# A change to a kernel

A Trainium2 kernel in raw Bass. Each change is traced through the code before it is run; then its result is given, and at the end why.

## The inputs

From the reference program:

~~~python
D_MODEL = 1024
BATCH = 1
SEQ = 256
DEPTH = 2
HEAD_DIM = 64
D_MIX = D_MODEL
A_WIDTH = D_MIX // 4
A_GROUPS = A_WIDTH // HEAD_DIM
CHUNK = 128
B_WIDTH = D_MIX // 2
B_HEADS = B_WIDTH // HEAD_DIM
DILATED_PATTERNS = ((128, 1), (512, 4), (2048, 16))
C_WIDTH = D_MIX - A_WIDTH - B_WIDTH
C_HEADS = C_WIDTH // HEAD_DIM
RET_CHUNK = 128
ROPE_BASE = 10000.0
IN_COLS = 2 * A_WIDTH + 3 * B_WIDTH + 4 * C_WIDTH
N_GROUPS = 4
EXPERTS_PER_GROUP = 4
N_EXPERTS = N_GROUPS * EXPERTS_PER_GROUP
TOP_K_INNER = 2
EXPERT_HIDDEN = D_MODEL // 2
EPS = 1e-6
kernel_name = 'hybrid_gmlp_dilated_retention_hmoe'
_drawn_inputs = setup_inputs
def setup_inputs(seed: int = 0) -> dict:
    key = jax.random.key(seed)
    ks = jax.random.split(key, 20)
    L, D = DEPTH, D_MODEL
    def nrm(k, shape, scale):
        return scale * jax.random.normal(k, shape, jnp.float32)
    return {
        'x': nrm(ks[0], (BATCH, SEQ, D), 1.0),
        'norm1': 1.0 + nrm(ks[1], (L, D), 0.05),
        'w_in': nrm(ks[2], (L, D, IN_COLS), D ** -0.5),
        'a_ln_g': 1.0 + nrm(ks[3], (L, A_WIDTH), 0.05),
        'a_ln_b': nrm(ks[4], (L, A_WIDTH), 0.02),
        'a_ws': nrm(ks[5], (L, A_GROUPS, CHUNK, CHUNK), CHUNK ** -0.5),
        'a_bs': 1.0 + nrm(ks[6], (L, A_GROUPS, CHUNK), 0.1),
        'ret_gn': 1.0 + nrm(ks[7], (L, C_WIDTH), 0.05),
        'w_out': nrm(ks[8], (L, D_MIX, D), D_MIX ** -0.5),
        'norm2': 1.0 + nrm(ks[9], (L, D), 0.05),
        'router_g': nrm(ks[10], (L, D, N_GROUPS), D ** -0.5),
        'router_gb': nrm(ks[11], (L, N_GROUPS), 0.01),
        'router_e': nrm(ks[12], (L, D, N_EXPERTS), D ** -0.5),
        'router_eb': nrm(ks[13], (L, N_EXPERTS), 0.01),
        'w_gate': nrm(ks[14], (L, N_EXPERTS, D, EXPERT_HIDDEN), D ** -0.5),
        'w_up': nrm(ks[15], (L, N_EXPERTS, D, EXPERT_HIDDEN), D ** -0.5),
        'w_down': nrm(ks[16], (L, N_EXPERTS, EXPERT_HIDDEN, D), EXPERT_HIDDEN ** -0.5),
        'final_norm': 1.0 + nrm(ks[17], (D,), 0.05),
    }
def setup_inputs(seed=0):
    import zlib
    import numpy as np
    out = dict(_drawn_inputs(seed))
    spreads = {}
    factors = {'a_ln_b': 4.402, 'router_gb': 2.902}
    for name, (base, spread) in spreads.items():
        noise = np.random.default_rng([zlib.crc32(name.encode()), seed]).standard_normal(out[name].shape)
        drawn = base * np.exp(spread * noise) if base else spread * noise
        out[name] = jnp.asarray(drawn.astype(out[name].dtype))
    for name, factor in factors.items():
        out[name] = (out[name] * factor).astype(out[name].dtype)
    return out
~~~

## The kernel

This version passes the check below. Parts that the changes do not touch are left out, as marked.

~~~python
import numpy as np
import concourse.bass as bass
from concourse import mybir
from contextlib import ExitStack
F32 = mybir.dt.float32
F32R = mybir.dt.float32r
I32 = mybir.dt.int32
ALU = mybir.AluOpType
ACT = mybir.ActivationFunctionType
AX = mybir.AxisListType
P = 128
D = 1024
SEQ = 256
DEPTH = 2
T = SEQ // P
DC = D // P
HD = 64
COLS = 512
HID = D // 2
HC = HID // P
A_W, B_W, C_W = D // 4, D // 2, D // 4
GROUPS, PER_GROUP = 4, 4
EXPERTS = GROUPS * PER_GROUP
PAIRS = EXPERTS // 2
SLOTS = P // 2
ROUTE = GROUPS + EXPERTS
EPS = 1e-6
NEG = -1e30
ROOT_MAGIC = float(0x5f3759df)
CONST_PARTS = [("ident", P), ("ones", P), ("logc", 3 * P), ("decay", 4 * 2 * P), ("cos", SEQ), ("sin", SEQ), ("swap", P),
# ... lines 31 to 35 left out
CONST_COLS = _n
CONST_FIRST = 2 * P
def constant_table():
    c = np.zeros((P, CONST_COLS), np.float32)
    def put(name, v):
        a, b = CONST_AT[name]
        c[:, a:b] = v.reshape(P, b - a)
    i = np.arange(P)
    put("ident", np.eye(P))
    def logc(t, s):
        d = t[:, None] - s[None, :]
        n = ((d >= 0) & (d <= 128)) * 1.0 + ((d >= 0) & (d % 4 == 0)) + ((d >= 0) & (d % 16 == 0))
        return np.where(n > 0, np.log(np.maximum(n, 1)), NEG)
# ... lines 49 to 66 left out
    put("slot", np.tile(1 + np.arange(SLOTS), (P, 1)))
    put("prio", np.tile(EXPERTS - np.arange(EXPERTS), (P, 1)))
# ... lines 69 to 71 left out
    def __init__(self, sem, turn, start=0):
        self.sem, self.turn, self.start = sem, turn, start
    def at(self, i, k):
        return i * self.turn + (k + self.start)
def hybrid_trunk(nc, x_in, norm1, w_in, a_ln_g, a_ln_b, a_ws, a_bs, ret_gn, w_out, norm2, router_g, router_gb,
                 router_e, router_eb, w_gate, w_up, w_down, final_norm, table, out):
    ctx = ExitStack()
    with ctx:
        ctx.enter_context(nc.allow_non_contiguous_dma("small parameters"))
        def sb(name, shape, dt=F32):
            return ctx.enter_context(nc.sbuf_tensor(name, shape, dt))
        def signal(name, turn, start=0):
            return Signal(ctx.enter_context(nc.semaphore(name)), turn, start)
        def settle(eng):
            eng.sem_inc(settled.sem)
        def over(name, shape, offset):
            return nc.alloc_sbuf_tensor_at(name, shape, F32R, offset=offset)
# ... lines 89 to 95 left out
        down_w = sb("down_w", [P, 2, HC, D])
        down_at = nc.sbuf_base - 4 * 2 * HC * D
        piece_lo = [over(f"piece_lo{s}", [P, DC, COLS], down_at + 4 * s * DC * COLS) for s in range(2)]
        piece = [down_w[:, s].rearrange("p c n -> p (c n)").rearrange("p (c n) -> p c n", c=DC) for s in range(2)]
# ... lines 100 to 106 left out
        at = 0
        def shared(cols):
            nonlocal at
            at += cols
            return gate_b[:, at - cols:at]
# ... lines 112 to 150 left out
        fullest = sb("fullest", [P, 1])
        more = sb("more", [P, 3])
        more_sum = sb("more_sum", [P, 1])
        last_f = sb("last_f", [P, 1])
        items = sb("items", [P, 2], I32)
# ... lines 156 to 163 left out
        psum = ctx.enter_context(nc.psum_tensor("psum", [P, 8, 512], F32))
        def C(name):
            a, b = CONST_AT[name]
            return const[:, a:b]
# ... lines 168 to 198 left out
        assigned, ranked, items_ready = signal("assigned", 1), signal("ranked", 2), signal("items_ready", 1)
# ... lines 200 to 210 left out
        VSTEPS, VITEM, GSTEPS = 107, 3, 4
# ... lines 212 to 220 left out
        BQ, BK, ZA, CQK, CVG, BV = range(6)
        PIECE_BANK = (0, 2, 0, 2, 0, 0)
        PIECE_AFTER = {ZA: BQ + 1, CQK: BK + 1, CVG: ZA + 1, BV: CVG + 1}
        PIECE_COL = {BQ: 2 * A_W, BK: 2 * A_W + B_W, CQK: 2 * A_W + 3 * B_W, ZA: 0, BV: 2 * A_W + 2 * B_W,
                     CVG: 2 * A_W + 3 * B_W + 2 * C_W}
        SPLIT = {ZA: 0, CVG: 1, BV: 2, 6: 3, 7: 4}
        HI_BUFFER = {ZA: 0, CVG: 0, BV: 1, 6: 0, 7: 1}
        HI_AFTER = {CVG: ZA + 1, BV: CQK + 1, 6: CVG + 1, 7: BV + 1}
        def part_of(k):
            t, b = k // 2, k % 2
            return slice(None), slice(4 * b, 4 * b + 4), slice(t * P, (t + 1) * P)
        block = ctx.enter_context(nc.Block())
        @block.sync
        def _(sp):
            sp.dma_start(x[:], x_in.rearrange("b (t p) d -> p (b t) d", p=P)).then_inc(x_loaded.sem, 16)
            sp.wait_ge(range_zeroed.sem, 1)
            with sp.Fori(0, DEPTH) as l:
                first = sp.value_load(items[0:1, 1:2], min_val=0, max_val=4 * PAIRS * DEPTH)
                def load_piece(j, src):
                    s = j % 2
                    if j < 2:
                        sp.wait_ge(downed.sem, downed.at(first, 0))
                    else:
                        sp.wait_ge(projected.sem, projected.at(l, j - 1))
                    settle(sp)
                    sp.dma_start(piece[s], src).then_inc(piece_loaded[s].sem, 16)
                def load_halves(dst, src, loaded, used, g, q, back=0, halves=(0, 1), experts=(0, 1)):
                    for b in halves:
# ... lines 249 to 273 left out
                for n in range(2):
# ... lines 275 to 277 left out
                    load_halves(gate_w[1], gate_d, gate_loaded[1], None, None, l * PAIRS + 1, experts=(1 - n,))
                sp.wait_ge(items_ready.sem, items_ready.at(l, 1))
                settle(sp)
                last = sp.value_load(items[0:1, 1:2], min_val=PAIRS, max_val=4 * PAIRS * DEPTH)
                def pair(g):
                    return sp.snap((g & (PAIRS - 1)) + l * PAIRS)
                def load_next(g, q, back=0):
                    load_halves(up_w, up_d, up_loaded, upped, g, q, back)
                    load_halves(down_w, down_d, down_loaded, downed, g, q, back)
                def load_gate(g, o, q, halves, back=0):
                    load_halves(gate_w[o], gate_d, gate_loaded[o], gated, g, q, back, halves)
# ... lines 289 to 308 left out
        def _(pool):
            def load_mix_params(l):
                row = lambda a: a[bass.ds(l, 1), :]
                pool.dma_start(gain1[:], norm1[bass.ds(l, 1)].rearrange("l (p c) -> (l p) c", c=DC)).then_inc(gain1_loaded.sem, 16)
                pool.dma_start(ws[:], a_ws[bass.ds(l, 1)].rearrange("l g t s -> (l t) g s")).then_inc(ws_loaded.sem, 16)
                for dst, src in [
                        (bs[:], a_bs[bass.ds(l, 1)].rearrange("l g t -> (l t) g")),
                        (ln_g[:], row(a_ln_g).to_broadcast([P, A_W])),
                        (ln_b[:], row(a_ln_b).to_broadcast([P, A_W])),
                        (gn_g[:], row(ret_gn).to_broadcast([P, C_W]))]:
                    pool.dma_start(dst, src).then_inc(mix_params_loaded.sem, 16)
            load_mix_params(0)
            with pool.Fori(0, DEPTH) as l:
                step = [0]
                def link(ins):
                    step[0] += 1
                    ins.then_inc(g_step.sem, 1)
                    pool.wait_ge(g_step.sem, g_step.at(l, step[0]))
# ... lines 327 to 369 left out
                ins.then_inc(tokens_ready.sem, 1)
                load_mix_params(pool.snap((l + 1) & (DEPTH - 1)))
                assert step[0] == GSTEPS, ("GSTEPS", step[0])
            pool.wait_ge(summed.sem, DEPTH + 1)
            pool.wait_ge(mix_params_loaded.sem, 16 * 4 * (DEPTH + 1))
            pool.wait_ge(gain1_loaded.sem, 16 * (DEPTH + 1))
            pool.wait_ge(ws_loaded.sem, 16 * (DEPTH + 1))
            pool.dma_start(za.rearrange("p t n -> p (t n)"),
                           final_norm.rearrange("(a n) -> a n", a=1).to_broadcast([P, D])).then_inc(final_loaded.sem, 16)
        @block.scalar
        def _(act):
            act.dma_start(const[:, 0:CONST_FIRST], table[:, 0:CONST_FIRST]).then_inc(ident_loaded.sem, 16)
            def square(t, dst):
                act.activation(dst[:], x[:, t, :], ACT.Square, accum_out=sumsq[:, t:t + 1]).then_inc(squared.sem, 1)
# ... lines 384 to 386 left out
            act.dma_start(const[:, CONST_FIRST:], table[:, CONST_FIRST:]).then_inc(const_loaded.sem, 16)
            with act.Fori(0, DEPTH) as l:
                def copy_turned(bank, count):
                    t, b = bank // 2, bank % 2
                    act.wait_ge(turned.sem, turned.at(l, count))
                    act.activation(hT[:, 4 * b:4 * b + 4, t * P:(t + 1) * P], psum[:, 4 + bank, :].rearrange("p (c t) -> p c t", c=4),
                                   ACT.Copy).then_inc(turn_copied_a.sem, 1)
                def split_hi(j):
                    act.wait_ge(piece_loaded[j % 2].sem, piece_loaded[j % 2].at(l, 16 * (j // 2 + 1)))
                    if j in HI_AFTER:
                        act.wait_ge(projected.sem, projected.at(l, HI_AFTER[j]))
                    for b in range(2):
                        act.activation(piece_hi[HI_BUFFER[j]][:, 4 * b:4 * b + 4, :], piece[j % 2][:, 4 * b:4 * b + 4, :],
                                       ACT.Copy).then_inc(piece_hi_ready.sem, 1)
                def copy_piece(j, dst):
                    act.wait_ge(projected.sem, projected.at(l, j + 1))
                    act.activation(dst, psum[:, PIECE_BANK[j], :], ACT.Copy).then_inc(proj_copied_a.sem, 1)
                def exps(k):
                    act.wait_ge(masked.sem, masked.at(l, k + 1))
                    for j in range(4):
                        act.activation(scores[:, j, 0:P], scores[:, j, 0:P], ACT.Exp, bias=nmax[:, k, j:j + 1],
                                       accum_out=denom[:, k, j:j + 1])
                        ins = act.activation(scores[:, j, P:3 * P], scores[:, j, P:3 * P], ACT.Exp,
                                             bias=nmax[:, k, 4 + j:5 + j], accum_out=denom[:, k, 4 + j:5 + j])
                    ins.then_inc(exped.sem, 1)
                def copy_probs(k):
                    act.wait_ge(probs_turned.sem, probs_turned.at(l, k + 1))
                    for b in (0, 2):
                        ins = act.activation(probsT[:, k, b].rearrange("p j t -> p (j t)"), psum[:, 4 + b, :], ACT.Copy)
                    ins.then_inc(probs_copied_a.sem, 1)
# ... lines 417 to 424 left out
                act.wait_ge(gelu_arg.sem, gelu_arg.at(l, 1))
                act.activation(work1[:], work0[:], ACT.Exp, scale=-2.0 * float(np.sqrt(2.0 / np.pi))).then_inc(gelu_exp.sem, 1)
                split_hi(CVG)
                copy_piece(CQK, qkc[:, 0:2, :].rearrange("p c t -> p (c t)"))
# ... lines 429 to 451 left out
                def copy_pick(n, o):
                    act.wait_ge(pick_turned.sem, pick_turned.at(n, 1))
                    act.activation(pickT[:, o].rearrange("p t n -> p (t n)"), psum[:, 6, 0:SEQ], ACT.Copy).then_inc(pickT_ready.sem, 1)
                act.wait_ge(items_ready.sem, items_ready.at(l, 1))
                settle(act)
                first = act.value_load(items[0:1, 0:1], min_val=0, max_val=4 * PAIRS * DEPTH)
                last = act.value_load(items[0:1, 1:2], min_val=PAIRS, max_val=4 * PAIRS * DEPTH)
                copy_pick(first + l, 0)
                def item(g, o):
                    act.wait_ge(gated.sem, gated.at(g, 2))
                    act.activation(sig, psum[:, 0, :], ACT.Exp, scale=-1.0).then_inc(gate_exp.sem, 1)
                    act.wait_ge(he_turned.sem, he_turned.at(g, 1))
                    act.activation(heT.rearrange("p c n -> p (c n)"), psum[:, 0, :], ACT.Copy).then_inc(heT_ready.sem, 1)
                    copy_pick(g + l + 1, 1 - o)
                    for n in range(2):
                        act.wait_ge(downed.sem, downed.at(g, n + 1))
                        act.activation(y[:, n * COLS:(n + 1) * COLS], psum[:, 2 + n, :], ACT.Copy).then_inc(y_ready.sem, 1)
                with act.Fori(first, last, 2) as g0:
                    for o in range(2):
                        item(act.snap(g0 + o), o)
                act.wait_ge(x_added.sem, x_added.at(last, -1))
                square(0, work0)
        @block.tensor
        def _(pe):
            for used in (gated, upped, downed):
                for _ in range(used.start):
                    pe.nop().then_inc(used.sem, 1)
            ident = C("ident")
            pe.wait_ge(ident_loaded.sem, 16)
            pe.wait_ge(x_loaded.sem, 16)
            pe.wait_ge(range_zeroed.sem, 1)
            with pe.Fori(0, DEPTH) as l:
                prev = pe.value_load(items[0:1, 1:2], min_val=0, max_val=4 * PAIRS * DEPTH)
                def turn(src, t):
                    for b in range(2):
                        for c in range(4 * b, 4 * b + 4):
                            ins = pe.transpose(psum[:, 4 + 2 * t + b, (c % 4) * P:(c % 4 + 1) * P], src[:, t, c::DC], ident)
                        ins.then_inc(turned.sem, 1)
                def keep_warm(n, bank):
                    for _ in range(n):
                        pe.matmul(psum[:, bank, :], ident, C("decay")[:, 0:COLS], start=True, stop=True)
                def piece_arrived(j):
                    pe.wait_ge(piece_loaded[j % 2].sem, piece_loaded[j % 2].at(l, 16 * (j // 2 + 1)))
                def three_products(j, o, t, wait=False):
                    w = piece_hi[HI_BUFFER[j]], piece_lo[j % 2]
                    parts = ((0, 0), (1, 0), (0, 1))
                    for c in range(DC):
                        if wait and c % 4 == 0:
                            if j == 6:
                                pe.wait_ge(piece6_split.sem, piece6_split.at(l, c // 4 + 1))
                            else:
                                pe.wait_ge(piece_split.sem, piece_split.at(l, 2 * min(SPLIT[j], 3) + c // 4 + 1))
                        for n, (a, b) in enumerate(parts):
                            ins = pe.matmul(o, hT_parts[a][:, c, t * P:(t + 1) * P], w[b][:, c, :], start=(c == 0 and n == 0),
                                            stop=(c == DC - 1 and n == len(parts) - 1))
                    return ins
                def project(j, between=None):
                    w, bank = piece[j % 2], PIECE_BANK[j]
                    piece_arrived(j)
                    if j in PIECE_AFTER:
                        pe.wait_ge(proj_copied_a.sem, proj_copied_a.at(l, PIECE_AFTER[j]))
                        pe.wait_ge(proj_copied_d.sem, proj_copied_d.at(l, PIECE_AFTER[j]))
                    if j in (BQ, BK, CQK):
                        for m in range(4):
                            o = psum[:, bank + m // 2, (m % 2) * SEQ:(m % 2 + 1) * SEQ]
                            for c in range(DC):
                                if j == BQ and m == 0:
                                    pe.wait_ge(turn_copied_d.sem, turn_copied_d.at(l, c + 1))
                                ins = pe.matmul(o, w[:, c, m * P:(m + 1) * P], hT[:, c, :], start=(c == 0), stop=(c == DC - 1))
                            if m == 3:
                                ins.then_inc(projected.sem, 1)
                    else:
                        pe.wait_ge(hT_split.sem, hT_split.at(l, 1))
                        for t in range(T):
                            if t == 1 and between is not None:
                                between()
                            ins = three_products(j, psum[:, bank + t, :], t, wait=(t == 0))
                        ins.then_inc(projected.sem, 1)
                def score(k):
# ... lines 531 to 536 left out
                    for j in range(4):
                        q, kk = qkb[rows, j, :], qkb[rows, 4 + j, :]
                        pe.matmul(psum[:, 4, j * P:(j + 1) * P], q[:, 0:P], kk[:, 0:P], start=True, stop=True)
                        ins = pe.matmul(psum[:, 5 + j // 2, (j % 2) * SEQ:(j % 2 + 1) * SEQ], q[:, P:SEQ], kk,
                                        start=True, stop=True)
                    ins.then_inc(scored.sem, 1)
                def turn_probs(k):
                    pe.wait_ge(exped.sem, exped.at(l, k + 1))
                    for b in range(3):
                        for j in range(4):
                            ins = pe.transpose(psum[:, 4 + b, j * P:(j + 1) * P], scores[:, j, b * P:(b + 1) * P], ident)
                    ins.then_inc(probs_turned.sem, 1)
                def attend(k, bank):
                    pe.wait_ge(probs_copied_a.sem, probs_copied_a.at(l, k + 1))
                    pe.wait_ge(probs_copied_d.sem, probs_copied_d.at(l, k + 1))
                    for j in range(4):
                        cols = slice((2 * j + k) * HD, (2 * j + k + 1) * HD)
                        pe.matmul(psum[:, bank, j * HD:(j + 1) * HD], probsT[:, k, 0, j], vb[:, 0, cols], start=True, stop=True)
                        o = psum[:, bank, (4 + j) * HD:(5 + j) * HD]
                        pe.matmul(o, probsT[:, k, 1, j], vb[:, 0, cols], start=True, stop=False)
                        ins = pe.matmul(o, probsT[:, k, 2, j], vb[:, 1, cols], start=False, stop=True)
                    ins.then_inc(attended.sem, 1)
                def retain():
                    pe.wait_ge(decayed.sem, decayed.at(l, 1))
                    for j in range(4):
                        v = slice(j * HD, (j + 1) * HD)
                        pe.matmul(psum[:, 2, j * HD:(j + 1) * HD], scores[:, j, 0:P], vgc[:, 0, v], start=True, stop=True)
                        o = psum[:, 2, (4 + j) * HD:(5 + j) * HD]
                        pe.matmul(o, scores[:, j, P:2 * P], vgc[:, 0, v], start=True, stop=False)
                        ins = pe.matmul(o, scores[:, j, 2 * P:3 * P], vgc[:, 1, v], start=False, stop=True)
                    ins.then_inc(retained.sem, 1)
                for t in range(T):
                    pe.wait_ge(x_added.sem, x_added.at(prev, t - 1))
                    turn(x, t)
                pe.wait_ge(spread_ready.sem, spread_ready.at(l, 1))
                pe.matmul(psum[:, 3, 0:SEQ], C("ones"), spread, start=True, stop=True).then_inc(rstd_spread.sem, 1)
                project(BQ)
                pe.wait_ge(const_loaded.sem, 16)
                pe.wait_ge(ws_loaded.sem, ws_loaded.at(l, 16))
                for g in range(4):
                    ins = pe.transpose(psum[:, 7, g * P:(g + 1) * P], ws[:, g, :], ident)
                ins.then_inc(ws_turned.sem, 1)
                project(BK)
                score(0)
                project(ZA)
                turn_probs(0)
                project(CQK)
                score(1)
                pe.wait_ge(proj_copied_a.sem, proj_copied_a.at(l, CQK + 1))
                pe.wait_ge(proj_copied_d.sem, proj_copied_d.at(l, CQK + 1))
                for n in range(2):
                    ins = pe.matmul(psum[:, 2 + n, :], C("swap"), qkc[:, 2 * n:2 * n + 2, :].rearrange("p c t -> p (c t)"),
                                    start=True, stop=True)
                ins.then_inc(swapped.sem, 1)
                project(CVG)
                turn_probs(1)
                pe.wait_ge(ws_masked.sem, ws_masked.at(l, 1))
                pe.wait_ge(rotated.sem, rotated.at(l, 1))
                for c in range(2):
                    if c == 1:
                        pe.wait_ge(probs_copied_a.sem, probs_copied_a.at(l, 2))
                    for tile in range(2):
                        for j in range(2):
                            rows = slice(HD * j, HD * (j + 1))
                            q, kk = rot[rows, c, :], rot[rows, 2 + c, :]
                            bank = (2, 3, 6, 7)[2 * c + j]
                            ins = pe.matmul(psum[:, bank, 0:SEQ] if tile == 0 else psum[:, bank, SEQ:SEQ + P],
                                            kk[:, tile * P:(tile + 1) * P], q[:, tile * P:], start=True, stop=True)
                ins.then_inc(inner_ready.sem, 1)
                project(BV, retain)
                pe.wait_ge(vn_ready.sem, vn_ready.at(l, 1))
                for t in range(T):
                    for g in range(4):
                        ins = pe.matmul(psum[:, 3, t * A_W + g * HD:t * A_W + (g + 1) * HD], wsT[:, g, :],
                                        za[:, t, A_W + g * HD:A_W + (g + 1) * HD], start=True, stop=True)
                ins.then_inc(spatial_done.sem, 1)
                pe.wait_ge(proj_copied_a.sem, proj_copied_a.at(l, BV + 2))
                attend(0, 4)
                attend(1, 5)
                pe.wait_ge(attn_stored.sem, attn_stored.at(l, 2))
                for t in range(T):
                    turn(h, t)
                for n in range(2):
                    for t in range(T):
                        pe.wait_ge(turn_copied_d.sem, turn_copied_d.at(l, DC + 2 * t + 2))
                        three_products(6 + n, psum[:, 2 * t + n, :], t, wait=(t == 0)).then_inc(out_done.sem, 1)
                for t in range(T):
                    pe.wait_ge(x_mixed.sem, x_mixed.at(l, t + 1))
                    turn(x, t)
                pe.wait_ge(rw_scaled.sem, rw_scaled.at(l, 1))
                for t in range(T):
                    pe.wait_ge(turn_copied_a.sem, turn_copied_a.at(l, 2 + 2 * t))
                    for c in range(DC):
                        ins = pe.matmul(psum[:, 0, t * ROUTE:(t + 1) * ROUTE], hT[:, c, t * P:(t + 1) * P], rw[:, c, :],
                                        start=(c == 0), stop=(c == DC - 1))
                ins.then_inc(routed.sem, 1)
                keep_warm(5, 3)
                pe.wait_ge(assigned.sem, assigned.at(l, 1))
                asg = r["assign"]
                pe.matmul(psum[:, 1, 0:32], C("before"), asg[:].rearrange("p t e -> p (t e)"), start=True, stop=False)
                pe.matmul(psum[:, 1, 16:32], C("ones"), asg[:, 0, :], start=False, stop=True).then_inc(ranked.sem, 1)
                pe.matmul(psum[:, 2, 0:EXPERTS], C("ones"), asg[:, 0, :], start=True, stop=False)
                pe.matmul(psum[:, 2, 0:EXPERTS], C("ones"), asg[:, 1, :], start=False, stop=True).then_inc(ranked.sem, 1)
                pe.wait_ge(tokens_ready.sem, tokens_ready.at(l, 1))
                def gather(n, o, b):
                    for c in range(4 * b, 4 * b + 4):
                        for t in range(T):
                            ins = pe.matmul(psum[:, 4 + b, (c % 4) * P:(c % 4 + 1) * P], h[:, t, c::DC],
                                            pick[:, o, t].rearrange("p e s -> p (e s)"), start=(t == 0), stop=(t == T - 1))
                    ins.then_inc(gathered.sem, 1)
                def turn_pick(n, o):
                    pe.wait_ge(picked.sem, picked.at(n, 2))
                    for t in range(T):
                        ins = pe.transpose(psum[:, 6, t * P:(t + 1) * P], pickw[:, o, t].rearrange("p e s -> p (e s)"), ident)
                    ins.then_inc(pick_turned.sem, 1)
                def item(g, u, o):
                    for bank, w, loaded, turn_of, done in ((0, gate_w[o], gate_loaded[o], u, gated), (1, up_w, up_loaded, g, upped)):
                        for c in range(DC):
                            if c % 4 == 0:
                                if bank == 0:
                                    pe.wait_ge(xT_ready.sem, xT_ready.at(g + l, c // 4 + 1))
                                pe.wait_ge(loaded[c // 4].sem, loaded[c // 4].at(turn_of, loaded[0].turn))
                            for e in range(2):
                                ins = pe.matmul(psum[e * SLOTS:(e + 1) * SLOTS, bank, :], xT[:, o, c, e * SLOTS:(e + 1) * SLOTS],
                                                w[:, e, c, :], start=(c == 0), stop=(c == DC - 1))
                            if c % 4 == 3:
                                ins.then_inc(done.sem, 1)
                    n = g + l + 1
                    pe.wait_ge(picked.sem, picked.at(n, 1))
                    gather(n, 1 - o, 0)
                    pe.wait_ge(he_ready.sem, he_ready.at(g, 1))
                    for c in range(HC):
                        ins = pe.transpose(psum[:, 0, c * P:(c + 1) * P], he[:, c::HC], ident)
                    ins.then_inc(he_turned.sem, 1)
                    gather(n, 1 - o, 1)
                    pe.wait_ge(x_added.sem, x_added.at(g, 0))
                    turn_pick(n, 1 - o)
                    pe.wait_ge(heT_ready.sem, heT_ready.at(g, 1))
                    for n2 in range(2):
                        pe.wait_ge(down_loaded[n2].sem, down_loaded[n2].at(g, 32))
                        for c in range(HC):
                            for e in range(2):
                                ins = pe.matmul(psum[e * SLOTS:(e + 1) * SLOTS, 2 + n2, :], heT[:, c, e * SLOTS:(e + 1) * SLOTS],
                                                down_w[:, e, c, n2 * COLS:(n2 + 1) * COLS], start=(c == 0), stop=(c == HC - 1))
                        ins.then_inc(downed.sem, 1)
                    pe.wait_ge(pickT_ready.sem, pickT_ready.at(n, 1))
                    for n2 in range(2):
                        pe.wait_ge(y_ready.sem, y_ready.at(g, n2 + 1))
                        for t in range(T):
                            pe.wait_ge(x_added.sem, x_added.at(g, 2 * n2 + t - 1))
                            pe.matmul(psum[:, 6 + t, :], pickT[:, o, t, :], y[:, n2 * COLS:(n2 + 1) * COLS],
                                      start=True, stop=True).then_inc(scattered.sem, 1)
                pe.wait_ge(picked.sem, picked.at(prev + l, 1))
                gather(None, 0, 0)
                gather(None, 0, 1)
                turn_pick(prev + l, 0)
                pe.wait_ge(items_ready.sem, items_ready.at(l, 1))
                settle(pe)
                first = pe.value_load(items[0:1, 0:1], min_val=0, max_val=4 * PAIRS * DEPTH)
                last = pe.value_load(items[0:1, 1:2], min_val=PAIRS, max_val=4 * PAIRS * DEPTH)
                with pe.Fori(first, last, 2) as g0:
                    u = pe.snap(g0 >> 1)
                    item(g0, u, 0)
                    item(pe.snap(g0 + 1), u, 1)
        @block.vector
        def _(dve):
            V = nc.vector
            def inverse_roots(m, link):
                link(V.tensor_scalar(half_bits[:, 0:m], meansq[:, 0:m].bitcast(I32), 1, None, ALU.logical_shift_right))
                link(V.tensor_scalar(guess_bits[:, 0:m], half_bits[:, 0:m], -1.0, ROOT_MAGIC, ALU.mult, ALU.add))
                y0 = guess_bits[:, 0:m].bitcast(F32)
                for n in range(3):
                    link(V.scalar_tensor_tensor(newton[:, 0:m], y0, -0.5, meansq[:, 0:m], ALU.mult, ALU.mult))
                    link(V.tensor_tensor(newton[:, 0:m], newton[:, 0:m], y0, ALU.mult))
                    ins = V.scalar_tensor_tensor(rstd[:, 0:m], newton[:, 0:m], 1.5, y0, ALU.add, ALU.mult)
                    if n < 2:
                        link(ins)
                    y0 = rstd[:, 0:m]
                return ins
            V.memset(last_f[:], 0.0).then_inc(v_item.sem, 1)
            V.memset(items[:], 0).then_inc(range_zeroed.sem, 1)
            for k in range(x_added.start):
                V.memset(more[:, k:k + 1], 0.0).then_inc(x_added.sem, 1)
            def square():
                V.tensor_tensor_reduce(out=h[:, 1, :], in0=x[:, 1, :], in1=x[:, 1, :], scale=1.0, scalar=0.0,
                                       op0=ALU.mult, op1=ALU.add, accum_out=sumsq[:, 1:2]).then_inc(summed.sem, 1)
# ... lines 723 to 726 left out
            with dve.Fori(0, DEPTH) as l:
                step = [0]
                def link(ins):
                    step[0] += 1
                    ins.then_inc(v_step.sem, 1)
                    dve.wait_ge(v_step.sem, v_step.at(l, step[0]))
                def split_lo(j, b):
                    part = slice(None), slice(4 * b, 4 * b + 4)
                    dve.wait_ge(piece_hi_ready.sem, piece_hi_ready.at(l, 2 * SPLIT[j] + b + 1))
                    V.tensor_tensor(piece_lo[j % 2][part], piece[j % 2][part], piece_hi[HI_BUFFER[j]][part].bitcast(F32),
                                    ALU.subtract).then_inc(piece_split.sem, 1)
                def copy_piece(j, dst):
                    dve.wait_ge(projected.sem, projected.at(l, j + 1))
                    V.tensor_copy(dst, psum[:, PIECE_BANK[j] + 1, :]).then_inc(proj_copied_d.sem, 1)
                def mask(k):
# ... lines 742 to 747 left out
                    for b in range(2):
                        link(V.scalar_tensor_tensor(scores[:, 2 * b:2 * b + 2, P:3 * P],
                                                    psum[:, 5 + b, :].rearrange("p (j s) -> p j s", j=2), HD ** -0.5,
                                                    logc[:, P:3 * P].unsqueeze(1).to_broadcast([P, 2, SEQ]), ALU.mult, ALU.add))
                    link(V.tensor_reduce(nmax[:, k, 0:4], scores[:, :, 0:P], AX.X, ALU.max, negate=True))
                    V.tensor_reduce(nmax[:, k, 4:8], scores[:, :, P:3 * P], AX.X, ALU.max, negate=True).then_inc(masked.sem, 1)
                def copy_probs(k):
                    dve.wait_ge(probs_turned.sem, probs_turned.at(l, k + 1))
                    V.tensor_copy(probsT[:, k, 1].rearrange("p j t -> p (j t)"), psum[:, 5, :]).then_inc(probs_copied_d.sem, 1)
                def store_attention(k, bank):
                    link(V.reciprocal(rdenom[:, k, :], denom[:, k, :]))
                    dve.wait_ge(attended.sem, attended.at(l, k + 1))
                    dst = h[:, :, A_W:A_W + B_W].rearrange("p t (j e d) -> p t j e d", e=2, d=HD)[:, :, :, k, :]
                    V.tensor_tensor(dst, psum[:, bank, :].rearrange("p (t j d) -> p t j d", t=T, j=4),
                                    rdenom[:, k, :].rearrange("p (t j) -> p t j", t=T).unsqueeze(3).to_broadcast([P, T, 4, HD]),
                                    ALU.mult).then_inc(attn_stored.sem, 1)
                def pick_next(n, col, o, between=None):
                    def plink(k, ins):
                        ins.then_inc(v_pick.sem, 1)
                        dve.wait_ge(v_pick.sem, v_pick.at(n, k))
                    cols = slice(0, 2) if isinstance(col, int) else bass.ds(col, 2)
                    for t in range(T):
                        ins = V.tensor_tensor(pick[:, o, t], C("slot").unsqueeze(1).to_broadcast([P, 2, SLOTS]),
                                              r["rank"][:, t, cols].unsqueeze(2).to_broadcast([P, 2, SLOTS]), ALU.is_equal)
                        if t == 0:
                            plink(1, ins)
                    ins.then_inc(picked.sem, 1)
                    dve.wait_ge(picked.sem, picked.at(n, 1))
                    if between is not None:
                        between()
                    for t in range(T):
                        ins = V.tensor_tensor(pickw[:, o, t], pick[:, o, t],
                                              r["cw"][:, t, cols].unsqueeze(2).to_broadcast([P, 2, SLOTS]), ALU.mult)
                        if t == 0:
                            plink(2, ins)
                    ins.then_inc(picked.sem, 1)
                    rk = r["rank"][:, :, cols]
                    plink(3, V.tensor_scalar(rk, rk, -float(SLOTS), None, ALU.add))
                def copy_tokens(n, o):
                    for b in range(2):
                        dve.wait_ge(gathered.sem, gathered.at(n, b + 1))
                        V.tensor_tensor(xT[:, o, 4 * b:4 * b + 4, :], psum[:, 4 + b, :].rearrange("p (c s) -> p c s", c=4),
                                        gain2[:, 4 * b:4 * b + 4].unsqueeze(2).to_broadcast([P, 4, P]), ALU.mult).then_inc(xT_ready.sem, 1)
# ... lines 791 to 793 left out
                link(inverse_roots(T, link))
                V.tensor_tensor(spread.rearrange("p (t q) -> p t q", t=T), C("ident").unsqueeze(1).to_broadcast([P, T, P]),
                                rstd[:, 0:T].unsqueeze(2).to_broadcast([P, T, P]), ALU.mult).then_inc(spread_ready.sem, 1)
                dve.wait_ge(gain1_loaded.sem, gain1_loaded.at(l, 16))
# ... lines 798 to 800 left out
                for c in range(DC):
# ... lines 802 to 805 left out
                    ins.then_inc(turn_copied_d.sem, 1)
                prev = dve.value_load(items[0:1, 1:2], min_val=0, max_val=4 * PAIRS * DEPTH)
                dve.wait_ge(const_loaded.sem, 16)
                dve.wait_ge(hT_hi_ready.sem, hT_hi_ready.at(l, 1))
# ... lines 810 to 853 left out
                dve.wait_ge(probs_turned.sem, probs_turned.at(l, 2))
                dec = C("decay").rearrange("p (j t) -> p j t", j=4)
                for j, bank in ((0, 2), (2, 6)):
                    link(V.tensor_tensor(scores[:, j:j + 2, 0:SEQ], psum[:, bank:bank + 2, 0:SEQ], dec[:, j:j + 2, :], ALU.mult))
                    ins = V.tensor_tensor(scores[:, j:j + 2, SEQ:SEQ + P], psum[:, bank:bank + 2, SEQ:SEQ + P],
                                          dec[:, j:j + 2, 0:P], ALU.mult)
                    if j == 0:
# ... lines 861 to 868 left out
                sq = work1[:, 512:1024].rearrange("p (k d) -> p k d", d=HD)
                link(V.tensor_reduce(gsum[:], o, AX.X, ALU.add))
                link(V.tensor_scalar(gsum[:], gsum[:], 1.0 / HD, None, ALU.mult))
                link(V.tensor_tensor(cen, o, gsum[:].unsqueeze(2).to_broadcast([P, 8, HD]), ALU.subtract))
                link(V.tensor_tensor(sq, cen, cen, ALU.mult))
                link(V.tensor_reduce(gsum[:], sq, AX.X, ALU.add))
                link(V.tensor_scalar(meansq[:], gsum[:], 1.0 / HD, EPS, ALU.mult, ALU.add))
                link(inverse_roots(8, link))
# ... lines 877 to 893 left out
                for n in range(2):
                    for t in range(T):
                        dve.wait_ge(out_done.sem, out_done.at(l, n * T + t + 1))
                        xs = x[:, t, n * COLS:(n + 1) * COLS]
                        ins = V.tensor_tensor(xs, psum[:, 2 * t + n, :], xs, ALU.add)
                        if n == 0:
# ... lines 900 to 907 left out
                R = {k: t[:] for k, t in r.items()}
                def both(op):
                    op(0)
                    link(op(1))
                both(lambda t: V.scalar_tensor_tensor(r["logit"][:, t, :], psum[:, 0, t * ROUTE:(t + 1) * ROUTE], rstd[:, t:t + 1],
                                                      rb[:], ALU.mult, ALU.add))
                gl = r["logit"][:, :, 0:GROUPS]
                link(V.tensor_reduce(R["gmax"], gl, AX.X, ALU.max))
                V.tensor_tensor(R["gsh"], gl, r["gmax"][:].to_broadcast([P, T, 4]), ALU.subtract)
                both(lambda t: V.scalar_tensor_tensor(r["geq"][:, t, :], r["logit"][:, t, 0:GROUPS], r["gmax"][:, t, :],
                                                      C("prio")[:, 0:GROUPS], ALU.is_equal, ALU.mult))
                link(V.tensor_reduce(R["gp"], R["geq"], AX.X, ALU.max))
                link(V.tensor_tensor(R["goh"], R["geq"], r["gp"][:].to_broadcast([P, T, 4]), ALU.is_equal))
                link(V.tensor_scalar(R["gpen"], R["goh"], -NEG, NEG, ALU.mult, ALU.add))
# ... lines 922 to 924 left out
                for m, eq, pr, oh, sel in (("m1", "eq1", "p1", "oh1", "sel"), ("m2", "eq2", "p2", "oh2", "sel2")):
                    if sel == "sel2":
                        link(V.scalar_tensor_tensor(R["sel2"], R["oh1"], 3 * NEG, R["sel"], ALU.mult, ALU.add))
                    link(V.tensor_reduce(R[m], R[sel], AX.X, ALU.max))
                    both(lambda t: V.scalar_tensor_tensor(r[eq][:, t, :], r[sel][:, t, :], r[m][:, t, :], C("prio"),
                                                          ALU.is_equal, ALU.mult))
                    link(V.tensor_reduce(R[pr], R[eq], AX.X, ALU.max))
                    link(V.tensor_tensor(R[oh], R[eq], r[pr][:].to_broadcast([P, T, EXPERTS]), ALU.is_equal))
                V.tensor_tensor(R["assign"], R["oh1"], R["oh2"], ALU.add).then_inc(assigned.sem, 1)
                V.tensor_tensor(R["d"], R["m2"], R["m1"], ALU.subtract).then_inc(route_args.sem, 1)
                dve.wait_ge(assigned.sem, assigned.at(l, 1))
                dve.wait_ge(ranked.sem, ranked.at(l, 1))
                link(V.scalar_tensor_tensor(R["rank"], psum[:, 1, 0:32].rearrange("p (t e) -> p t e", t=T), 1.0, R["assign"],
                                            ALU.add, ALU.mult))
                def combine_weights():
                    dve.wait_ge(route_exps.sem, route_exps.at(l, 1))
                    V.tensor_scalar(R["e1"], R["e"], 1.0, None, ALU.add)
                    link(V.tensor_reduce(R["gsum"], R["gexp"], AX.X, ALU.add))
                    V.reciprocal(R["gw"], R["gsum"])
                    link(V.reciprocal(R["w1"], R["e1"]))
                    link(V.tensor_tensor(R["w1"], R["w1"], R["gw"], ALU.mult))
                    V.tensor_tensor(R["cw"], R["oh1"], r["w1"][:].to_broadcast([P, T, EXPERTS]), ALU.mult)
                    link(V.tensor_tensor(R["w2"], R["w1"], R["e"], ALU.mult))
                    link(V.tensor_tensor(R["t1"], R["oh2"], r["w2"][:].to_broadcast([P, T, EXPERTS]), ALU.mult))
                    link(V.tensor_tensor(R["cw"], R["cw"], R["t1"], ALU.add))
                pick_next(prev + l, 0, 0, combine_weights)
                dve.wait_ge(ranked.sem, ranked.at(l, 2))
                link(V.tensor_reduce(fullest[:], psum[:, 2, 0:EXPERTS], AX.X, ALU.max))
                V.tensor_copy(items[:, 0:1], last_f[:])
                for k in range(3):
                    ins = V.tensor_scalar(more[:, k:k + 1], fullest[:], SLOTS * (k + 1) + 0.5, float(PAIRS), ALU.is_gt, ALU.mult)
                link(ins)
                link(V.tensor_reduce(more_sum[:], more[:], AX.X, ALU.add))
                link(V.scalar_tensor_tensor(last_f[:], last_f[:], float(PAIRS), more_sum[:], ALU.add, ALU.add))
                V.tensor_copy(items[:, 1:2], last_f[:]).then_inc(items_ready.sem, 1)
                assert step[0] == VSTEPS, ("VSTEPS", step[0])
                dve.wait_ge(items_ready.sem, items_ready.at(l, 1))
                settle(dve)
                first = dve.value_load(items[0:1, 0:1], min_val=0, max_val=4 * PAIRS * DEPTH)
                last = dve.value_load(items[0:1, 1:2], min_val=PAIRS, max_val=4 * PAIRS * DEPTH)
                copy_tokens(first + l, 0)
                def item(g, o):
                    istep = [0]
                    def ilink(ins):
                        istep[0] += 1
                        ins.then_inc(v_item.sem, 1)
                        dve.wait_ge(v_item.sem, v_item.at(g, istep[0] + 1))
                    pick_next(g + l + 1, dve.snap(((g + 1) & (PAIRS - 1)) * 2), 1 - o)
                    dve.wait_ge(gate_exp.sem, gate_exp.at(g, 1))
                    ilink(V.tensor_scalar(sig, sig, 1.0, None, ALU.add))
                    ilink(V.reciprocal(sig, sig))
                    ilink(V.tensor_tensor(sig, sig, psum[:, 0, :], ALU.mult))
                    dve.wait_ge(upped.sem, upped.at(g, 2))
                    V.tensor_tensor(he, sig, psum[:, 1, :], ALU.mult).then_inc(he_ready.sem, 1)
                    copy_tokens(g + l + 1, 1 - o)
                    for n in range(2):
                        for t in range(T):
                            k = 2 * n + t
                            dve.wait_ge(scattered.sem, scattered.at(g, k + 1))
                            xs = x[:, t, n * COLS:(n + 1) * COLS]
                            V.tensor_tensor(xs, psum[:, 6 + t, :], xs, ALU.add).then_inc(x_added.sem, 1)
                    dve.wait_ge(x_added.sem, x_added.at(g, 4))
                    assert istep[0] == VITEM, ("VITEM", istep[0])
                with dve.Fori(first, last, 2) as g0:
                    for o in range(2):
                        item(dve.snap(g0 + o), o)
                square()
            step = [0]
            def link(ins):
                step[0] += 1
                ins.then_inc(v_last.sem, 1)
                dve.wait_ge(v_last.sem, step[0])
            dve.wait_ge(squared.sem, squared.at(DEPTH, 1))
            dve.wait_ge(summed.sem, summed.at(DEPTH, 1))
            link(V.tensor_scalar(meansq[:, 0:T], sumsq[:], 1.0 / D, EPS, ALU.mult, ALU.add))
            link(inverse_roots(T, link))
            dve.wait_ge(final_loaded.sem, 16)
            for t in range(T):
                V.scalar_tensor_tensor(h[:, t, :], x[:, t, :], rstd[:, t:t + 1], za.rearrange("p t n -> p (t n)"),
                                       ALU.mult, ALU.mult).then_inc(out_ready.sem, 1)
NAMES = ["x", "norm1", "w_in", "a_ln_g", "a_ln_b", "a_ws", "a_bs", "ret_gn", "w_out", "norm2", "router_g", "router_gb",
         "router_e", "router_eb", "w_gate", "w_up", "w_down", "final_norm"]
def kernel(**inputs):
    import concourse.bacc as bacc
    from concourse.bass_utils import run_bass_kernel_spmd as run
    nc = bacc.Bacc("TRN2", target_bir_lowering=False, num_devices=1)
    arrays, args = {}, []
    for name in NAMES:
        a = np.ascontiguousarray(inputs[name])
        arrays[f"in_{name}"] = a
        args.append(nc.dram_tensor(f"in_{name}", a.shape, mybir.dt.from_np(a.dtype), kind="ExternalInput").ap())
    arrays["table"] = constant_table()
    args.append(nc.dram_tensor("table", (P, CONST_COLS), F32, kind="ExternalInput").ap())
    args.append(nc.dram_tensor("out", (1, SEQ, D), F32, kind="ExternalOutput").ap())
# ... lines 1019 to 1021 left out
~~~

## The check

Each version is built for the chip and then run in the instruction-level simulator with its race detector on. The run must end, and the outputs must be finite and agree with the reference within bounds. A version can fail by a data race, a semaphore race, a deadlock, NaN or inf, wrong values, a read of memory that it has not written, or a refusal by the build. The simulator fills memory that was never written with NaN and refuses most reads of bytes that still belong to an earlier tile.

## Change 1, to the kernel above

~~~diff
--- before.py
+++ after.py
@@ -489,7 +489,7 @@
                         ins.then_inc(turned.sem, 1)
                 def keep_warm(n, bank):
                     for _ in range(n):
-                        pe.matmul(psum[:, bank, :], ident, C("decay")[:, 0:COLS], start=True, stop=True)
+                        pe.matmul(psum[:, bank, :], ident, piece[0][:, 0, :], start=True, stop=True)
                 def piece_arrived(j):
                     pe.wait_ge(piece_loaded[j % 2].sem, piece_loaded[j % 2].at(l, 16 * (j // 2 + 1)))
                 def three_products(j, o, t, wait=False):
@@ -568,8 +568,10 @@
                 for t in range(T):
                     pe.wait_ge(x_added.sem, x_added.at(prev, t - 1))
                     turn(x, t)
+                keep_warm(2, 0)
                 pe.wait_ge(spread_ready.sem, spread_ready.at(l, 1))
                 pe.matmul(psum[:, 3, 0:SEQ], C("ones"), spread, start=True, stop=True).then_inc(rstd_spread.sem, 1)
+                keep_warm(1, 0)
                 project(BQ)
                 pe.wait_ge(const_loaded.sem, 16)
                 pe.wait_ge(ws_loaded.sem, ws_loaded.at(l, 16))
@@ -630,7 +632,7 @@
                         ins = pe.matmul(psum[:, 0, t * ROUTE:(t + 1) * ROUTE], hT[:, c, t * P:(t + 1) * P], rw[:, c, :],
                                         start=(c == 0), stop=(c == DC - 1))
                 ins.then_inc(routed.sem, 1)
-                keep_warm(5, 3)
+                keep_warm(3, 3)
                 pe.wait_ge(assigned.sem, assigned.at(l, 1))
                 asg = r["assign"]
                 pe.matmul(psum[:, 1, 0:32], C("before"), asg[:].rearrange("p t e -> p (t e)"), start=True, stop=False)
@@ -689,12 +691,11 @@
                 pe.wait_ge(picked.sem, picked.at(prev + l, 1))
                 gather(None, 0, 0)
                 gather(None, 0, 1)
-                turn_pick(prev + l, 0)
                 pe.wait_ge(items_ready.sem, items_ready.at(l, 1))
                 settle(pe)
-                first = pe.value_load(items[0:1, 0:1], min_val=0, max_val=4 * PAIRS * DEPTH)
                 last = pe.value_load(items[0:1, 1:2], min_val=PAIRS, max_val=4 * PAIRS * DEPTH)
-                with pe.Fori(first, last, 2) as g0:
+                turn_pick(prev + l, 0)
+                with pe.Fori(prev, last, 2) as g0:
                     u = pe.snap(g0 >> 1)
                     item(g0, u, 0)
                     item(pe.snap(g0 + 1), u, 1)
@@ -947,22 +948,25 @@
                     link(V.tensor_tensor(R["w2"], R["w1"], R["e"], ALU.mult))
                     link(V.tensor_tensor(R["t1"], R["oh2"], r["w2"][:].to_broadcast([P, T, EXPERTS]), ALU.mult))
                     link(V.tensor_tensor(R["cw"], R["cw"], R["t1"], ALU.add))
-                pick_next(prev + l, 0, 0, combine_weights)
-                dve.wait_ge(ranked.sem, ranked.at(l, 2))
-                link(V.tensor_reduce(fullest[:], psum[:, 2, 0:EXPERTS], AX.X, ALU.max))
-                V.tensor_copy(items[:, 0:1], last_f[:])
-                for k in range(3):
-                    ins = V.tensor_scalar(more[:, k:k + 1], fullest[:], SLOTS * (k + 1) + 0.5, float(PAIRS), ALU.is_gt, ALU.mult)
-                link(ins)
-                link(V.tensor_reduce(more_sum[:], more[:], AX.X, ALU.add))
-                link(V.scalar_tensor_tensor(last_f[:], last_f[:], float(PAIRS), more_sum[:], ALU.add, ALU.add))
-                V.tensor_copy(items[:, 1:2], last_f[:]).then_inc(items_ready.sem, 1)
+                def count_items():
+                    dve.wait_ge(ranked.sem, ranked.at(l, 2))
+                    link(V.tensor_reduce(fullest[:], psum[:, 2, 0:EXPERTS], AX.X, ALU.max))
+                    V.tensor_copy(items[:, 0:1], last_f[:])
+                    for k in range(3):
+                        ins = V.tensor_scalar(more[:, k:k + 1], fullest[:], SLOTS * (k + 1) + 0.5, float(PAIRS), ALU.is_gt, ALU.mult)
+                    link(ins)
+                    link(V.tensor_reduce(more_sum[:], more[:], AX.X, ALU.add))
+                    link(V.scalar_tensor_tensor(last_f[:], last_f[:], float(PAIRS), more_sum[:], ALU.add, ALU.add))
+                    V.tensor_copy(items[:, 1:2], last_f[:]).then_inc(items_ready.sem, 1)
+                def after_pick():
+                    count_items()
+                    combine_weights()
+                pick_next(prev + l, 0, 0, after_pick)
                 assert step[0] == VSTEPS, ("VSTEPS", step[0])
+                copy_tokens(prev + l, 0)
                 dve.wait_ge(items_ready.sem, items_ready.at(l, 1))
                 settle(dve)
-                first = dve.value_load(items[0:1, 0:1], min_val=0, max_val=4 * PAIRS * DEPTH)
                 last = dve.value_load(items[0:1, 1:2], min_val=PAIRS, max_val=4 * PAIRS * DEPTH)
-                copy_tokens(first + l, 0)
                 def item(g, o):
                     istep = [0]
                     def ilink(ins):
@@ -985,7 +989,7 @@
                             V.tensor_tensor(xs, psum[:, 6 + t, :], xs, ALU.add).then_inc(x_added.sem, 1)
                     dve.wait_ge(x_added.sem, x_added.at(g, 4))
                     assert istep[0] == VITEM, ("VITEM", istep[0])
-                with dve.Fori(first, last, 2) as g0:
+                with dve.Fori(prev, last, 2) as g0:
                     for o in range(2):
                         item(dve.snap(g0 + o), o)
                 square()
~~~

### Trace

1. Hunks, in order.
 - `keep_warm`: the moving operand changes from `C("decay")[:, 0:COLS]` to `piece[0][:, 0, :]`, a view of `down_w[:, 0]`.
 - Top of the PE layer loop: adds `keep_warm(2, 0)` before the `spread_ready` wait and `keep_warm(1, 0)` before `project(BQ)`. Both write PSUM bank 0.
 - After routing: `keep_warm(5, 3)` becomes `keep_warm(3, 3)`, bank 3.
 - PE: `turn_pick(prev + l, 0)` (bank 6) moves after the `items_ready` wait; `first` goes and `Fori` starts at `prev`.
 - DVE: counting moves into `count_items`, which runs with `combine_weights` inside `pick_next`'s `between`.
 - DVE: `copy_tokens(prev + l, 0)` moves ahead of the `items_ready` wait; `Fori` starts at `prev`.

2. Operand legality of the new matmul. `down_w = sb("down_w", [P, 2, HC, D])` defaults to F32. `piece[s]` is `down_w[:, s]` regrouped to DC=8 by COLS=512 (4*1024 = 8*512), so `piece[0][:, 0, :]` is [128, 512] in SBUF, F32. The stationary operand is `ident`, [128, 128]. The output is 512 fp32, exactly one 2 KiB bank. `project(BQ)` already uses columns of the same view as a stationary operand. Shape and memory are legal.

3. Who writes `piece[0][:, 0, :]` before the first new read, at l=0? The writer is `sp.dma_start(piece[s], src).then_inc(piece_loaded[s].sem, 16)` for j=0. Its waits are `range_zeroed` ≥ 1 and `downed.at(first, 0)`, with first=0 from the zeroed `items`; the latter is met by PE's `nop` increments of `used.start` at the top. SP also issues the `x` load earlier.
 PE, up to `keep_warm(2, 0)` at l=0, waits on `ident_loaded` 16, `x_loaded` 16, `range_zeroed` 1, and `x_added.at(prev, t - 1)` for t=0 and 1. The last is met at l=0 by the DVE memsets over `range(x_added.start)`. It then issues 16 transposes of `x`.
 None of those waits is on `piece_loaded[0]`. The first is in `piece_arrived(j)`, called inside `project(BQ)`, after all three added matmuls.

4. Does `x_loaded` order the piece indirectly, since both DMAs go out from SP? The `x` DMA is the earlier one, so its completion says nothing about a later DMA. The Trainium skill's DMA page says that DMAs on one queue are not completion-ordered and that the full completion semaphore is the ordering a kernel has. The piece is 128*8*512*4 = 2 MiB, which at that page's 436 GB/s plus about 2 µs is several µs; `x` is 1 MiB. When `x` lands, the piece can be in flight or just starting.
 In the reverse direction, could the DMA be held until the matmul has read? SP's waits are met by the DVE memset and by PE nops that precede the transposes. No increment comes after `keep_warm`. So PE's read and the DMA's write of the same `down_w[:, 0]` bytes have no order either way.

5. Does the second added call close it? `keep_warm(1, 0)` follows `spread_ready.at(l, 1)`, which DVE raises after the `x` sums and `inverse_roots`. Part of that chain (lines 791 to 793) is not printed. It does not matter: the two matmuls before that wait are already exposed.

6. Layer 1. Before `load_piece(0)`, SP waits `downed.at(first, 0)`, so PE's reads of the down weights are done. PE in layer 1 waits `x_added.at(prev, t - 1)`, then turns `x` and runs `keep_warm(2, 0)`, again without `piece_loaded[0]`. The same unordered pair exists.

7. `keep_warm(3, 3)` comes after the out projections, when `down_w` may be refilled with expert weights through `load_halves(down_w, down_d, ...)`. The body and issue points are partly left out, so no claim is made. The old operand, `decay`, was constant after `const_loaded`.

8. Do the NaN or stale products reach results? At l=0 nothing has written `down_w` unless the DMA has landed. `project(BQ)` then starts every group in bank 0 with `start=(c == 0)`, covering m=0 and m=1 (columns 0:512), so the data is overwritten. The harm is the access itself, not values downstream. Bank 0 is also free of readers: PE waited `he_ready` and `heT_ready` in the last item, and those follow the DVE read and the ACT copy.

9. Moved `turn_pick`: is there a cycle? PE waits `items_ready`, raised in `count_items` after `ranked.at(l, 2)`, which PE incremented before. `combine_weights` then waits `route_exps` from ACT; its increment is in unprinted ACT lines. DVE next raises `picked` to 2, and PE's `turn_pick` continues. ACT, past `items_ready`, waits on `pick_turned` in `copy_pick`, which PE supplies. No printed cycle appears.

10. Moved `copy_tokens(prev + l, 0)`: it waits `gathered` 1 and 2. PE's two `gather` calls precede its `items_ready` wait and need `picked` 1, raised before `after_pick`. It closes.

11. Is `prev` equal to the old `first`? `items[:, 0:1]` copies `last_f` before the update, and `items[:, 1:2]` holds that same value from the previous layer, or 0 at l=0. With `fullest` ≤ 64, layer 0 runs 0 to 8 and layer 1 starts at 8 either way. ACT still reads `items[0:1, 0:1]` after `items_ready`. Equal.

12. `link` count: `count_items` and `combine_weights` make the same calls as before, only reordered, and the `VSTEPS` assert stands after `pick_next`. `combine_weights` still runs before `cw` is read in `pickw`. Unchanged.

13. Weighing. The reordering in steps 9 to 12 holds. The fault is step 3: the PE read of `piece[0]` against SP's load, with no semaphore between them on any schedule. If the read wins in layer 0, it also touches unwritten bytes, but that depends on timing and its product is overwritten. The forecast is that the race detector reports the unordered SBUF accesses first.

Verdict before the run: it fails with a data race (chance of passing: 4 in 100).

### Result

The version read memory that it had not written, or went out of bounds.

~~~text
RuntimeError: Attempt to read data for sbuf tensor down_w (id: 12) accessed memory that's uninitialized
~~~

## Trying a fix

Step 3 already found it: the uninitialized bytes of `down_w` are those `keep_warm(2, 0)` reads through `piece[0][:, 0, :]` in layer 0. `x[:, 0, 0:COLS]` supplies 512 columns already waited for at every call, including the `keep_warm(3, 3)` call that step 7 left open.

~~~diff
--- before.py
+++ after.py
@@ -490,5 +490,5 @@
                 def keep_warm(n, bank):
                     for _ in range(n):
-                        pe.matmul(psum[:, bank, :], ident, piece[0][:, 0, :], start=True, stop=True)
+                        pe.matmul(psum[:, bank, :], ident, x[:, 0, 0:COLS], start=True, stop=True)
                 def piece_arrived(j):
                     pe.wait_ge(piece_loaded[j % 2].sem, piece_loaded[j % 2].at(l, 16 * (j // 2 + 1)))
~~~

PE has waited for `x_loaded` and `x_added` at the top, and for `x_mixed` before routing. The next DVE writes of `x` wait for `out_done` or `scattered`, which PE raises later. No count or space changes. The dtype of `x` is unprinted but likely F32, as its transposes with `ident` suggest. A hidden fault in the moved counting, `turn_pick` or `copy_tokens` remains possible, but their printed waits close, so a pass is expected. Chance of passing: 88 in 100.

The patched version passed the check.

The run confirms that the early matmuls pass once they read `x`; the patched version was not run on a chip. The patch cures the fault and adds no wait. All three `keep_warm` calls and the reordering stay, and only the change's choice of `piece[0]` as operand is given up. The F32 dtype of `x` was a guess at a left-out line. The message names only `down_w`; that the read was that of `keep_warm(2, 0)` is inferred from its place as the first printed read of it. No run tested a hunk alone, nor whether `keep_warm(3, 3)` would have failed on the piece.

## Why change 1 failed

The deciding rule is that a plain matmul may read its operands' bytes only after something has written them, even where the product is thrown away; it comes from the check's statement. Before the change, `project(BQ)` waited in `piece_arrived(j)` ahead of its reads of the piece, and `keep_warm` read only `decay`, after `const_loaded`. On a chip the product is overwritten, so the outputs would likely be unharmed (not run).

The trace in hindsight. Steps 3 and 4 found the right pair. Step 13 went wrong in ranking the race first: it set the unwritten read aside because that "depends on timing", and assumed that the race detector speaks before the memory check. The printed facts leaned the other way. Step 4 itself has the piece issued behind `x`, and step 3 has it behind SP's waits, while PE passes `x_loaded` and, its other waits met, has little more than 16 transposes before `keep_warm(2, 0)`. No printed line fills `down_w` earlier, so layer 0 was likely to meet unwritten bytes. The missing order is real too; the message does not report it.

Step 8 is right that bank 0 is overwritten and that the harm is the access itself; step 13 was wrong to count the overwritten product against the unwritten read, since the check objects to the read. Step 6's layer 1 pair likely cannot give this message, as `down_w` has been written by then. The patched version keeps all three `keep_warm` calls on `x`, so the calls' places and their PSUM banks were not the fault. Steps 9 to 12 agree with the pass of the reordered code.

To carry over. When a read is added or moved ahead of its buffer's load wait, find the first write of the bytes it reads in the first trip; if nothing writes them earlier, the read can meet unwritten bytes and fail the check, even where its result is discarded.
